# A change to a kernel

A Trainium2 kernel in Tile for eight cores. Each change is traced through the code before it is run; then its result is given, and at the end why.

## The inputs

From the reference program:

~~~python
D_MODEL = 1024
BATCH = 1
SEQ = 256
DEPTH = 1
D_MIX = D_MODEL
ATTN_WIDTH = D_MIX // 2
CONV_WIDTH = D_MIX - ATTN_WIDTH
N_HEADS = 8
HEAD_DIM = ATTN_WIDTH // N_HEADS
CONV_KERNEL = 31
MOBA_BLOCK = 256
MOBA_TOPK = 3
Q_CHUNK = 64
ROPE_THETA = 10000.0
D_FF = -(-8 * D_MODEL // (3 * 256)) * 256
EPS = 1e-6
D_IN = 3 * ATTN_WIDTH + 2 * CONV_WIDTH
kernel_name = "hymba_conformer_moba_swiglu"
_drawn_inputs = setup_float32
def setup_float32(seed: int = 0) -> dict:
    key = jax.random.key(0)
    ks = jax.random.split(key, 16)
    f32 = jnp.float32
    L = DEPTH
    def nrm(k, shape, scale):
        return jax.random.normal(k, shape, f32) * scale
    return {
        "x": jax.random.normal(ks[0], (BATCH, SEQ, D_MODEL), f32),
        "norm1_g": 1.0 + nrm(ks[1], (L, D_MODEL), 0.02),
        "w_in": nrm(ks[2], (L, D_MODEL, D_IN), D_MODEL ** -0.5),
        "glu_b": nrm(ks[3], (L, 2 * CONV_WIDTH), 0.02),
        "q_norm_g": 1.0 + nrm(ks[4], (L, HEAD_DIM), 0.02),
        "k_norm_g": 1.0 + nrm(ks[5], (L, HEAD_DIM), 0.02),
        "dw_w": nrm(ks[6], (L, CONV_KERNEL, CONV_WIDTH), CONV_KERNEL ** -0.5),
        "dw_b": nrm(ks[7], (L, CONV_WIDTH), 0.02),
        "conv_ln_g": 1.0 + nrm(ks[8], (L, CONV_WIDTH), 0.02),
        "conv_ln_b": nrm(ks[9], (L, CONV_WIDTH), 0.02),
        "w_out": nrm(ks[10], (L, D_MIX, D_MODEL), D_MIX ** -0.5),
        "norm2_g": 1.0 + nrm(ks[11], (L, D_MODEL), 0.02),
        "w_gate": nrm(ks[12], (L, D_MODEL, D_FF), D_MODEL ** -0.5),
        "w_up": nrm(ks[13], (L, D_MODEL, D_FF), D_MODEL ** -0.5),
        "w_down": nrm(ks[14], (L, D_FF, D_MODEL), D_FF ** -0.5),
    }
def setup_float32(seed=0):
    import zlib
    import numpy as np
    out = dict(_drawn_inputs(seed))
    spreads = {}
    factors = {'norm1_g': 4.977,
     'glu_b': 6.43,
     'q_norm_g': 8.0,
     'k_norm_g': 8.0,
     'dw_b': 9.299,
     'conv_ln_g': 19.186,
     'conv_ln_b': 19.161,
     'norm2_g': 4.096}
    for name, (base, spread) in spreads.items():
        noise = np.random.default_rng([zlib.crc32(name.encode()), seed]).standard_normal(out[name].shape)
        drawn = base * np.exp(spread * noise) if base else spread * noise
        out[name] = __import__('jax').numpy.asarray(drawn.astype(out[name].dtype))
    for name, factor in factors.items():
        out[name] = (out[name] * factor).astype(out[name].dtype)
    return out
def setup_inputs():
    return {k: jnp.asarray(v).astype(jnp.bfloat16) for k, v in setup_float32(0).items()}
~~~

## The kernel

This version passes the check below.

~~~python
import numpy as np
from concourse import mybir
import concourse.bass as bass
F32 = mybir.dt.float32
BF = mybir.dt.bfloat16
ALU = mybir.AluOpType
ACTF = mybir.ActivationFunctionType
AX = mybir.AxisListType
G = [list(range(8))]
ALLAX = ("core_a", "core_b", "hbm")
def input_shard_spec():
    return {
        "w_out": (None, None, ALLAX),
        "w_gate": (None, None, ALLAX),
        "w_up": (None, None, ALLAX),
        "w_down": (None, None, ALLAX),
        "dw_w": (None, None, ALLAX),
        "dw_b": (None, ALLAX),
        "conv_ln_g": (None, ALLAX),
        "conv_ln_b": (None, ALLAX),
        "norm2_g": (None, ALLAX),
    }
def _consts():
    pos = np.arange(256, dtype=np.float32)
    inv = (10000.0 ** (-np.arange(0, 64, 2, dtype=np.float32) / 64)).astype(np.float32)
    ang = pos[:, None] * inv[None, :]
    cos, sin = np.cos(ang), np.sin(ang)
    tab = np.stack([cos, -sin, sin], 1).reshape(2, 128, 3, 32).transpose(1, 0, 2, 3)
    return tab.reshape(128, 192)
def kernel(tc, ins, outs):
    nc = tc.nc
    cs_d = nc.inline_tensor(_consts(), name="c_cs")
    x = ins["x"][0]
    out = outs[0][0]
    w_in = ins["w_in"][0]
    sync = mybir.DependencyInfo(mybir.DependencyClass.Sync, mybir.DependencyReason.DATA)
    def after(later, earlier):
        tc.add_manual_dep(later.ins, earlier.ins.name, sync, reason="load placement")
    with tc.sbuf_pool(name="sb", bufs=1) as sb, tc.psum_pool(name="ps", bufs=1) as ps, \
            nc.allow_non_contiguous_dma(reason="column slices"):
        T = lambda shape, dt, name: sb.tile(shape, dt, name=name)
        def P(shape, dt, name, tag):
            return ps.tile(shape, dt, name=name, tag=tag, bufs=4 if tag == "mm" else 2)
        stg = [T([128, 9, 2], F32, f"stg{t}") for t in range(2)]
        SP = ((0, 64), (64, 64), (128, 128))
        mix = [T([128, 8, n], BF, f"mix{q}") for q, (_, n) in enumerate(SP)]
        h2 = [T([128, 8, 128], BF, f"h2_{t}") for t in range(2)]
        s2g = [T([128, 8, 1], F32, f"s2g{t}") for t in range(2)]
        ag = [[T([128, w, 128], BF, f"ag{t}{f}") for f, w in enumerate((8, 8, 6))] for t in range(2)]
        y = [T([128, 8, 128], BF, f"y{t}") for t in range(2)]
        shared = stg + s2g + mix + h2 + ag[0] + ag[1] + y
        xh = [T([128, 2, 512], BF, f"xh{c}") for c in range(2)]
        g1n = T([8, 128], BF, "g1n")
        win = [T([128, 8, 64], BF, f"win{b}") for b in range(5)]
        cs = T([128, 192], F32, "cs")
        gqk = T([128, 2, 64], BF, "gqk")
        dwn = T([31, 64], BF, "dwn")
        glun = T([2, 64], BF, "glun")
        dwbn = T([1, 64], BF, "dwbn")
        lnn = T([2, 64], BF, "lnn")
        g2n = T([1, 128], BF, "g2n")
        x_own = T([128, 2, 128], BF, "x_own")
        wout = T([128, 8, 128], BF, "wout")
        wg = T([128, 8, 352], BF, "wg")
        wu = T([128, 8, 352], BF, "wu")
        wd = T([128, 22, 128], BF, "wd")
        xr = x.rearrange("(t p) f -> p t f", p=128)
        wv = w_in.rearrange("(k p) (b f) -> p k b f", p=128, f=512)
        with tc.manual_schedule(), \
                tc.collective(replica_groups=G, shared_outs=[t[:] for t in shared], sems=15) as cc:
            *sem_st, sem_y0, sem_ya, sem_y1 = cc.sems
            sem_st, sem_q = sem_st[0:2], sem_st[2:]
            sem_m, sem_h, sem_s, sem_f = sem_q[0:3], sem_q[3:5], sem_q[5:3:-1], sem_q[6:10]
            def loads(items):
                done, todo, group = {}, [], []
                for k, (eng, tile, o, i) in enumerate(items):
                    if not isinstance(eng, tuple):
                        if group:
                            done[(s, 16 * len(group))] = group
                        s, group = tc.alloc_semaphore(f"ld_{tile.name}"), []
                    group.append(tile[:])
                    todo.append((eng[0] if isinstance(eng, tuple) else eng, o, i, s))
                done[(s, 16 * len(group))] = group
                with tc.tile_critical(done=done):
                    for eng, o, i, s in todo:
                        eng.dma_start(out=o, in_=i).then_inc(s, 16)
            def gather(dst, src, sem, pattern="R p f -> S p R f", **sizes):
                inc = cc.remote_dma_broadcast_einops(dst, src, remote_sem=sem, repeat=pattern, strict_dest=False,
                                                      sizes=sizes or None)
                cc.wait_inc(sem, inc, acquire=[dst])
            dum = T([128, 512], BF, "dum")
            nc.vector.memset(dum[:], 0.0)
            junk = T([1, 4], F32, "junk")
            nc.scalar.preload_act_table(ACTF.Exp)
            nc.scalar.dma_start(out=g1n[:], in_=ins["norm1_g"][0].rearrange("(k f) -> k f", f=128))
            for c in range(2):
                nc.sync.dma_start(out=xh[c][:], in_=xr[:, :, c * 512:(c + 1) * 512])
            nc.sync.dma_start(out=dwn[:], in_=ins["dw_w"][0])
            apid = nc.scalar.partition_id()
            for b in (4, 3):
                nc.scalar.dma_start(out=win[b][:], in_=wv[:, :, b, bass.ds(apid * 64, 64)])
            spid = nc.sync.partition_id()
            glu2 = ins["glu_b"][0].rearrange("(u f) -> u f", u=2)[:, bass.ds(spid * 64, 64)]
            wl = [(nc.sync, win[b], win[b][:], wv[:, :, b, bass.ds(spid * 64, 64)]) for b in range(3)]
            nc.sync.dma_start(out=glun[:], in_=glu2)
            nc.sync.dma_start(out=win[1][:], in_=wv[:, :, 1, bass.ds(spid * 64, 64)])
            loads(wl[0:1] + [((nc.sync,), dwbn, dwbn[:], ins["dw_b"][:, :])] + wl[2:3])
            nc.sync.dma_start(out=g2n[:], in_=ins["norm2_g"][:, :])
            for i, n in enumerate(("conv_ln_g", "conv_ln_b")):
                nc.sync.dma_start(out=lnn[i:i + 1, :], in_=ins[n][:, :])
            onesf = T([128, 128], F32, "ones")
            nc.gpsimd.memset(onesf[:], 1.0)
            ident = T([128, 128], BF, "ident")
            nc.gpsimd.affine_select(out=ident[:], in_=onesf[:], pattern=[[-1, 128]], compare_op=ALU.is_equal,
                                    fill=0.0, base=0, channel_multiplier=1)
            nc.gpsimd.dma_start(out=cs[:], in_=cs_d[:, :])
            for i, n in enumerate(("q_norm_g", "k_norm_g")):
                nc.gpsimd.dma_start(out=gqk[:, i, :], in_=ins[n][0].partition_broadcast(128))
            mask = T([128, 256], BF, "mask")
            nc.vector.memset(mask[:], 0.0)
            nc.gpsimd.affine_select(out=mask[:, 128:256], in_=mask[:, 0:128], pattern=[[-1, 128]],
                                    compare_op=ALU.is_ge, fill=-1e30, base=0, channel_multiplier=1)
            hsh = T([128, 288], BF, "hsh")
            nc.vector.memset(hsh[:, 0:30], 0.0)
            nc.vector.memset(hsh[:, 285:288], 0.0)
            for t in range(2):
                nc.vector.memset(stg[t][:, 8, 0:1], 0.0)
                nc.vector.memset(stg[t][:, 8, 1:2], 1e-6 / (2 ** 18 if t else 1))
            mhalf = T([128, 4], F32, "mhalf")
            nc.vector.memset(mhalf[:], -0.5)
            onecb = T([128, 1], BF, "onecb")
            nc.vector.memset(onecb[:], 1.0)
            onesr = T([1, 128], BF, "onesr")
            nc.vector.memset(onesr[:], 1.0)
            identf = T([128, 128], F32, "identf")
            nc.vector.tensor_copy(identf[:], ident[:])
            ident2 = T([128, 64], BF, "ident2")
            for h in range(2):
                hs = slice(64 * h, 64 * h + 64)
                nc.vector.tensor_copy(ident2[hs, :], ident[hs, hs])
            eps8 = T([128, 8], F32, "eps8")
            nc.vector.memset(eps8[:], 1e-6 / 8)
            warm = [0]
            def dummies(n, wp=None, tag="sm"):
                if wp is None:
                    warm[0] += 1
                    wp = P([128, 512], F32, f"warm{warm[0]}", tag)[:]
                for _ in range(n):
                    nc.tensor.matmul(wp, lhsT=dum[:, 0:128], rhs=dum[:, 0:wp.shape[-1]], start=True, stop=True)
            nc.sync.dma_start(out=x_own[:], in_=xr[:, :, bass.ds(spid * 128, 128)])
            wov = ins["w_out"][0].rearrange("(s r p) f -> s p r f", s=2, p=64)
            for s in range(2):
                nc.sync.dma_start(out=wout[64 * s:64 * s + 64], in_=wov[s])
            wgv = ins["w_gate"][0].rearrange("(k p) f -> p k f", p=128)
            wuv = ins["w_up"][0].rearrange("(k p) f -> p k f", p=128)
            nc.sync.dma_start(out=wg[:, 0:2], in_=wgv[:, 0:2])
            w0 = P([128, 512], F32, "w0", "mm")[:]
            dummies(5, w0)
            ssx = T([128, 2, 2], F32, "ssx")
            sqj = T([128, 2, 512], BF, "sqj")
            sqk = T([128, 2, 512], BF, "sqk")
            def squares(c):
                nc.scalar.activation(out=sqj[:, c], in_=xh[c][:, 0, :], func=ACTF.Square, scale=1.0 / 32,
                                     accum_out=ssx[:, 0, c:c + 1])
                nc.vector.scalar_tensor_tensor(out=sqk[:, c], in0=xh[c][:, 1, :], scalar=1.0 / 1024, in1=xh[c][:, 1, :],
                                               op0=ALU.mult, op1=ALU.mult, accum_out=ssx[:, 1, c:c + 1])
            g1p = P([128, 8], BF, "g1p", "sm")
            nc.tensor.transpose(g1p[:], g1n[:], ident[0:8, 0:8])
            sc1 = T([128, 8], F32, "sc1")
            xgT = T([128, 8, 256], BF, "xgT")
            xts = {}
            def xT(k):
                xts[k] = P([128, 2, 128], BF, f"xt{k}", {2: "sm", 3: "mm", 4: "mm", 5: "mm", 7: "sm"}.get(k, "xt"))[:]
                for t in range(2):
                    nc.tensor.transpose(xts[k][:, t, :], xh[k // 4][:, t, (k % 4) * 128:(k % 4) * 128 + 128], ident[:])
            def xev(k, eng):
                src = xts[k].rearrange("p t f -> p (t f)")
                if eng == "v":
                    nc.vector.tensor_scalar(out=xgT[:, k, :], in0=src, scalar1=sc1[:, k:k + 1], scalar2=None,
                                            op0=ALU.mult)
                else:
                    nc.scalar.activation(out=xgT[:, k, :], in_=src, func=ACTF.Copy, scale=sc1[:, k:k + 1])
            v1t = P([128, 16], F32, "v1t", "sm")
            v1p = v1t[:]
            squares(0)
            nc.vector.tensor_copy(sc1[:], g1p[:])
            xT(0)
            dummies(1, w0)
            for h in range(2):
                hs = slice(64 * h, 64 * h + 64)
                nc.tensor.matmul(v1t[hs, :], lhsT=dwn[:], rhs=ident[0:31, h:h + 31:2], start=True, stop=True)
            xT(1)
            xT(2)
            squares(1)
            xev(0, "v")
            sc2 = T([128, 16], F32, "sc2")
            nc.vector.tensor_scalar(out=sc2[:], in0=v1p, scalar1=0.5, scalar2=None, op0=ALU.mult)
            msx = T([128, 2], F32, "msx")
            nc.vector.scalar_tensor_tensor(out=msx[:], in0=ssx[:, :, 0], scalar=1e-6, in1=ssx[:, :, 1], op0=ALU.add,
                                           op1=ALU.add)
            rsx = T([128, 2], F32, "rsx")
            nc.gpsimd.tensor_tensor(out=rsx[:], in0=msx[:], in1=mhalf[:, 0:2], op=ALU.pow)
            dg = T([128, 16, 64], BF, "dg")
            def taps(eng, j0, j1):
                sh = [128, j1 - j0, 64]
                eng.tensor_tensor(out=dg[:, j0:j1], in0=ident2[:].unsqueeze(1).to_broadcast(sh),
                                  in1=sc2[:, j0:j1].unsqueeze(2).to_broadcast(sh), op=ALU.mult)
            xT(3)
            xev(1, "v")
            xT(4)
            xT(5)
            xev(2, "s")
            xev(3, "s")
            taps(nc.gpsimd, 5, 16)
            xT(6)
            xT(7)
            xev(4, "v")
            xev(5, "s")
            xev(6, "v")
            xev(7, "s")
            taps(nc.vector, 0, 5)
            rbp = P([128, 128], F32, "rbp", "sm")
            rbc = T([128, 128], F32, "rbc")
            ga = {u: P([128, 128], F32, f"ga{u}", "mm")[:] for u in (4, 3)}
            def glu(u, k):
                for t in range(2):
                    nc.tensor.matmul(ga[u][64 * t:64 * t + 64, :], lhsT=win[u][:, k, :],
                                     rhs=xgT[:, k, t * 128:(t + 1) * 128], start=(k == 0), stop=(k == 7))
            for k in range(5):
                glu(4, k)
            for t in range(2):
                nc.tensor.matmul(rbp[64 * t:64 * t + 64, :], lhsT=rsx[:, t:t + 1].to_broadcast([128, 64]),
                                 rhs=identf[:], start=True, stop=True)
            glu(4, 5)
            glu(4, 6)
            glu(4, 7)
            v1q = P([128, 2], F32, "v1q", "sm")
            for h in range(2):
                nc.tensor.matmul(v1q[64 * h:64 * h + 64, :], lhsT=glun[:], rhs=ident[0:2, 0:2], start=True, stop=True)
            for k in range(8):
                glu(3, k)
            nc.vector.tensor_copy(rbc[:], rbp[:])
            hgg, glb = (T([128, 1], F32, n) for n in ("hgg", "glb"))
            nc.scalar.mul(hgg[:], v1q[:, 1:2], 0.5)
            nc.scalar.copy(glb[:], v1q[:, 0:1])
            gsv = T([128, 128], F32, "gsv")
            nc.vector.tensor_tensor(out=gsv[:], in0=ga[4], in1=rbc[:], op=ALU.mult)
            th = T([128, 128], F32, "th")
            nc.scalar.activation(out=th[:], in_=gsv[:], func=ACTF.Tanh, scale=0.5, bias=hgg[:])
            asv = T([128, 128], F32, "asv")
            nc.vector.tensor_tensor(out=asv[:], in0=ga[3], in1=rbc[:], op=ALU.mult)
            th1 = T([128, 128], F32, "th1")
            nc.vector.tensor_scalar(out=th1[:], in0=th[:], scalar1=1.0, scalar2=None, op0=ALU.add)
            for t, o in ((0, 30), (1, 157)):
                hs = slice(64 * t, 64 * t + 64)
                nc.vector.scalar_tensor_tensor(out=hsh[hs, o:o + 128], in0=asv[hs], scalar=glb[hs], in1=th1[hs],
                                               op0=ALU.add, op1=ALU.mult)
            nc.vector.tensor_copy(hsh[64:128, 29:157], hsh[0:64, 30:158])
            nc.vector.tensor_copy(hsh[0:64, 158:286], hsh[64:128, 157:285])
            At = T([128, 2, 4, 32], F32, "At")
            Bt = T([128, 2, 2, 2, 32], F32, "Bt")
            tabs = cs[:, 0:192].rearrange("p (t c d) -> p t c d", t=2, c=3)
            g4 = gqk.rearrange("p i (s d) -> p (i s) d", s=2)
            nc.gpsimd.tensor_tensor(out=At[:], in0=tabs[:, :, 0, :].unsqueeze(2).to_broadcast([128, 2, 4, 32]),
                                    in1=g4.unsqueeze(1).to_broadcast([128, 2, 4, 32]), op=ALU.mult)
            for s in range(2):
                nc.gpsimd.tensor_tensor(out=Bt[:, :, :, s, :],
                                        in0=tabs[:, :, 1 + s, :].unsqueeze(2).to_broadcast([128, 2, 2, 32]),
                                        in1=gqk[:, :, 32 - 32 * s:64 - 32 * s].unsqueeze(1).to_broadcast([128, 2, 2, 32]),
                                        op=ALU.mult)
            qk = {i: P([128, 2, 64], F32, f"qk{i}", "mm")[:] for i in (1, 0)}
            for i in (1, 0):
                for t in range(2):
                    for k in range(8):
                        nc.tensor.matmul(qk[i][:, t, :], lhsT=xgT[:, k, t * 128:(t + 1) * 128], rhs=win[i][:, k, :],
                                         start=(k == 0), stop=(k == 7))
            v_ps = {}
            def value(t):
                v_ps[t] = P([128, 64], F32, f"v_ps{t}", "mm")[:]
                for k in range(8):
                    nc.tensor.matmul(v_ps[t], lhsT=xgT[:, k, t * 128:(t + 1) * 128], rhs=win[2][:, k, :],
                                     start=(k == 0), stop=(k == 7))
            s_ps = [P([128, 256], F32, f"s{t}", "mm") for t in range(2)]
            for t in range(2):
                n = 128 * (t + 1)
                nc.tensor.matmul(s_ps[t][:, 0:n], lhsT=ident[:], rhs=mask[:, 256 - n:256], start=True, stop=False)
            cv = [P([128, 64], F32, f"cv{t}", "xt")[:] for t in range(2)]
            for t in range(2):
                nc.tensor.matmul(cv[t], lhsT=onesr[:], rhs=dwbn[:], start=True, stop=False)
            for t in range(2):
                for j in range(16):
                    op = nc.tensor.matmul(cv[t], lhsT=hsh[:, 2 * j + 128 * t:2 * j + 128 * t + 128], rhs=dg[:, j, :],
                                          start=False, stop=(j == 15))
                    if j == (13, 15)[t]:
                        cvi = op
                for w, src, k0, k1 in (((wg, wgv, 2, 4),), ((wg, wgv, 4, 8), (wu, wuv, 0, 7)))[t]:
                    ld = nc.sync.dma_start(out=w[:, k0:k1], in_=src[:, k0:k1])
                    after(ld, cvi)
            sqd = T([128, 64], F32, "sqd")
            ssq = T([128, 2, 2], F32, "ssq")
            m1 = T([128, 2, 2, 64], F32, "m1")
            m2 = T([128, 2, 2, 2, 32], F32, "m2")
            m2f = m2[:].rearrange("p t i s d -> p t i (s d)")
            y4 = T([128, 2, 2], F32, "y4")
            r4 = T([128, 2, 2], F32, "r4")
            rk = T([128, 2, 64], F32, "rk")
            qkb = T([128, 2, 2, 64], BF, "qkb")
            def qk_squares(i):
                for t in range(2):
                    nc.scalar.activation(out=sqd[:], in_=qk[i][:, t, :], func=ACTF.Square, accum_out=ssq[:, i, t:t + 1])
            def qk_norm(i):
                return nc.vector.scalar_tensor_tensor(out=y4[:, i, :], in0=msx[:], scalar=64e-6, in1=ssq[:, i, :],
                                                      op0=ALU.mult, op1=ALU.add)
            def qk_pow(i):
                nc.gpsimd.tensor_tensor(out=r4[:, i, :], in0=y4[:, i, :], in1=mhalf[:, 0:2], op=ALU.pow)
            def rope_cos(i):
                return nc.vector.tensor_tensor(out=m1[:, :, i, :], in0=qk[i],
                                               in1=At[:, :, 2 * i:2 * i + 2, :].rearrange("p t s d -> p t (s d)"),
                                               op=ALU.mult)
            def rope_sin(i):
                qkh = qk[i].rearrange("p t (s d) -> p t s d", s=2)
                for s_ in range(2):
                    op = nc.vector.tensor_tensor(out=m2[:, :, i, s_, :], in0=qkh[:, :, 1 - s_, :],
                                                 in1=Bt[:, :, i, s_, :], op=ALU.mult)
                return op
            qk_squares(1)
            qk_squares(0)
            qk_norm(1)
            qk_pow(1)
            rope_cos(1)
            rope_sin(1)
            rope_cos(0)
            nc.vector.tensor_tensor(out=rk[:], in0=m1[:, :, 1, :], in1=m2f[:, :, 1, :], op=ALU.add)
            rope_sin(0)
            s4 = T([128, 2, 2], F32, "s4")
            csq = T([128, 2, 64], F32, "csq")
            cvs = T([128, 2, 64], F32, "cvs")
            for t in range(2):
                nc.scalar.activation(out=cvs[:, t, :], in_=cv[t], func=ACTF.Copy, scale=1.0 / 512,
                                     accum_out=s4[:, t, 0:1])
                nc.scalar.activation(out=csq[:, t, :], in_=cv[t], func=ACTF.Square,
                                           scale=512.0 ** -0.5 / (512.0 if t else 1.0),
                                           accum_out=s4[:, t, 1:2])
                gather(stg[t][:, 0:8], s4[:, t, :], sem_st[t])
            for t in range(2):
                nc.vector.tensor_scalar(out=qkb[:, t, 1, :], in0=rk[:, t, :], scalar1=r4[:, 1, t:t + 1], scalar2=8.0,
                                        op0=ALU.mult, op1=ALU.mult)
                nc.vector.tensor_tensor(out=qkb[:, t, 0, :], in0=m1[:, t, 0, :], in1=m2f[:, t, 0, :], op=ALU.add)
                if t == 0:
                    qk_norm(0)
                    qk_pow(0)
            wdv = ins["w_down"][0].rearrange("(p j) f -> p j f", j=22)
            v_sb = T([128, 2, 64], BF, "v_sb")
            qkT = [T([64, 2, 128], BF, f"qkT{t}") for t in range(2)]
            value(0)
            v2p = P([128, 4], F32, "v2p", "sm")
            nc.tensor.matmul(v2p[64:128, 0:2], lhsT=lnn[:], rhs=ident[0:2, 0:2], start=True, stop=True)
            nc.tensor.matmul(v2p[:, 3:4], lhsT=g2n[:], rhs=ident[0:1, 0:1], start=True, stop=True)
            hln = T([128, 2], F32, "hln")
            nc.scalar.mul(hln[64:128, :], v2p[64:128, 0:2], 0.5)
            g2 = T([128, 1], F32, "g2")
            nc.scalar.copy(g2[:], v2p[:, 3:4])
            for t in range(2):
                tq = P([64, 2, 128], BF, f"tq{t}", "sm")
                for i in range(2):
                    nc.tensor.transpose(tq[:, i, :], qkb[:, t, i, :], ident[:])
                nc.scalar.copy(qkT[t][:], tq[:])
            for t in range(2):
                for u in range(t + 1):
                    nc.tensor.matmul(s_ps[t][:, u * 128:u * 128 + 128], lhsT=qkT[t][:, 0, :], rhs=qkT[u][:, 1, :],
                                     start=False, stop=(u == t))
            value(1)
            nm = T([128, 2], F32, "nm")
            bs = T([128, 2], F32, "bs")
            smx = T([128, 2], F32, "smx")
            rc = T([128, 2], BF, "rc")
            pe = T([128, 3, 128], BF, "pe")
            pev = lambda tl, t: tl[:, t:2 * t + 1, :].rearrange("p b f -> p (b f)")
            def rowmax(t):
                nc.vector.tensor_reduce(out=nm[:, t:t + 1], in_=s_ps[t][:, 0:128 * (t + 1)], axis=AX.X, op=ALU.max,
                                        negate=True)
            def bias(t):
                nc.vector.tensor_tensor(out=bs[:, t:t + 1], in0=nm[:, t:t + 1], in1=r4[:, 0, t:t + 1], op=ALU.mult)
            def expo(t):
                nc.scalar.activation(out=pev(pe, t), in_=s_ps[t][:, 0:128 * (t + 1)], func=ACTF.Exp,
                                     scale=r4[:, 0, t:t + 1], bias=bs[:, t:t + 1], accum_out=smx[:, t:t + 1])
            mus = T([128, 2, 2], F32, "mus")
            ve = T([128, 2], F32, "ve")
            rl = T([128, 2], F32, "rl")
            m1s = T([128, 1], F32, "m1s")
            def moments(t):
                nc.vector.tensor_reduce(out=mus[:, t, :], in_=stg[t][:].rearrange("p r a -> p a r"), axis=AX.X, op=ALU.add)
            def variance(t, m):
                nc.vector.scalar_tensor_tensor(out=ve[:, t:t + 1], in0=m, scalar=m, in1=mus[:, t, 1:2],
                                               op0=ALU.mult, op1=ALU.subtract, reverse1=True)
                nc.gpsimd.tensor_tensor(out=rl[:, t:t + 1], in0=ve[:, t:t + 1], in1=mhalf[:, 0:1], op=ALU.pow)
            moments(0)
            nc.vector.tensor_scalar(out=v_sb[:, 0, :], in0=v_ps[0], scalar1=rsx[:, 0:1], scalar2=None, op0=ALU.mult)
            variance(0, mus[:, 0, 0:1])
            moments(1)
            rowmax(0)
            nc.scalar.mul(m1s[:], mus[:, 1, 0:1], 1.0 / 512)
            z = T([128, 2, 64], BF, "z")
            zA, zB = ([P([128, 128], F32, f"z{n}{t}", ("sm", "xt")[t]) for t in range(2)] for n in "AB")
            pt = T([128, 3, 128], BF, "pt")
            tz = T([128, 2, 128], F32, "tz")
            yh = T([128, 2, 128], F32, "yh")
            co = T([128, 2, 128], BF, "co")
            at_sb = T([64, 2, 128], BF, "at_sb")
            H = slice(64, 128)
            def zT(t):
                for zz in (zB, zA):
                    nc.tensor.matmul(zz[t][64:128, :], lhsT=z[:, t, :], rhs=ident[:], start=True, stop=True)
            def tanh(t):
                nc.scalar.activation(out=tz[H, t, :], in_=zA[t][H, :], func=ACTF.Tanh, scale=hln[H, 0:1],
                                     bias=hln[H, 1:2])
            def affine(t):
                nc.vector.tensor_scalar(out=yh[H, t, :], in0=zB[t][H, :], scalar1=hln[H, 0:1], scalar2=hln[H, 1:2],
                                        op0=ALU.mult, op1=ALU.add)
            def conv_out(t):
                return nc.vector.scalar_tensor_tensor(out=co[H, t, :], in0=tz[H, t, :], scalar=1.0, in1=yh[H, t, :],
                                                      op0=ALU.add, op1=ALU.mult)
            def probs(t):
                ptp = [P([128, 128], BF, f"ptp{t}{b}", "mm") for b in range(t + 1)]
                for b in range(t + 1):
                    nc.tensor.transpose(ptp[b][:], pe[:, t + b, :], ident[:])
                return ptp
            at = {}
            def attend(t):
                at[t] = P([64, 128], F32, f"attn{t}", "mm")[:]
                for b in range(t + 1):
                    nc.tensor.matmul(at[t], lhsT=v_sb[:, b, :], rhs=pt[:, t + b, :], start=(b == 0), stop=(b == t))
            rcb = T([64, 2, 128], F32, "rcb")
            def recip(t):
                with nc.allow_low_precision(reason="the divided values are rounded to bf16 as well"):
                    nc.vector.reciprocal(rc[:, t:t + 1], smx[:, t:t + 1])
            def spread(t, copy):
                rcp = P([64, 128], F32, f"rcp{t}", "mm")
                nc.tensor.matmul(rcp[:], lhsT=rc[:, t:t + 1].to_broadcast([128, 64]), rhs=ident[:], start=True, stop=True)
                return lambda: copy(rcb[:, t, :], rcp[:])
            def ratio(t):
                nc.vector.tensor_tensor(out=at_sb[:, t, :], in0=at[t], in1=rcb[:, t, :], op=ALU.mult)
            def norm(t):
                eng, src, mean = (nc.gpsimd, cvs[:, 1, :], m1s[:]) if t else (nc.vector, cv[0], mus[:, 0, 0:1])
                eng.tensor_scalar(out=z[:, t, :], in0=src, scalar1=mean, scalar2=rl[:, t:t + 1], op0=ALU.subtract,
                                  op1=ALU.mult)
            def part(q):
                p0, n = SP[q]
                return slice(p0 % 128, p0 % 128 + n), p0 // 128
            xo = [P([128, n], F32, f"xo{q}", "mm" if q == 2 else "sm")[:] for q, (_, n) in enumerate(SP)]
            def own(q):
                nc.tensor.matmul(xo[q], lhsT=x_own[:, part(q)[1], :], rhs=ident[:, part(q)[0]], start=True, stop=False)
            variance(1, m1s[:])
            bias(0)
            expo(0)
            norm(0)
            norm(1)
            rowmax(1)
            dummies(1, zB[0][:])
            dummies(1, zA[0][:])
            zT(0)
            ptp0 = probs(0)
            recip(0)
            bias(1)
            tanh(0)
            expo(1)
            spread0 = spread(0, nc.vector.tensor_copy)
            nc.scalar.activation(out=v_sb[:, 1, :], in_=v_ps[1], func=ACTF.Copy, scale=rsx[:, 1:2])
            affine(0)
            nc.vector.tensor_copy(pt[:, 0, :], ptp0[0][:])
            dummies(3, zA[1][:])
            attend(0)
            spread0()
            ld = nc.sync.dma_start(out=wu[:, 7:8], in_=wuv[:, 7:8])
            after(ld, conv_out(0))
            ratio(0)
            zT(1)
            ptp1 = probs(1)
            recip(1)
            own(0)
            own(1)
            tanh(1)
            spread1 = spread(1, nc.scalar.copy)
            nc.scalar.copy(pt[:, 1, :], ptp1[0][:])
            affine(1)
            nc.vector.tensor_copy(pt[:, 2, :], ptp1[1][:])
            spread1()
            conv_out(1)
            attend(1)
            dummies(2, zA[1][:])
            ratio(1)
            def pos(tile, q):
                p0, n = SP[q]
                return tile[:, p0 // 128, p0 % 128:p0 % 128 + n]
            def mix_send(q, conv):
                src = pos(co[H] if conv else at_sb, q)
                inc = cc.remote_dma_broadcast_einops(mix[q][H if conv else slice(0, 64)], src, remote_sem=sem_m[q],
                                                     repeat="R p f -> S p R f", strict_dest=False)
                if not conv:
                    cc.wait_inc(sem_m[q], 2 * inc, acquire=[mix[q][:]])
            mix_send(0, True)
            mix_send(0, False)
            mix_send(1, True)
            mix_send(1, False)
            mix_send(2, True)
            mix_send(2, False)
            x2g = T([128, 2, 128], BF, "x2g")
            x2s = T([128, 2, 128], BF, "x2s")
            x2b = T([128, 2, 128], BF, "x2b")
            s2 = T([128, 2], F32, "s2")
            def norm2(t):
                sp2 = P([128, 1], F32, f"sp2{t}", "sm" if t else "xt")
                nc.tensor.matmul(sp2[:], lhsT=x2s[:, t, :], rhs=onecb[:], start=True, stop=True)
                op = nc.vector.tensor_copy(s2[:, t:t + 1], sp2[:])
                inc = cc.remote_dma_broadcast_einops(s2g[t][:], s2[:, t:t + 1], remote_sem=sem_s[t],
                                                     repeat="R p f -> S p R f", strict_dest=False)
                cc.wait_inc(sem_s[t], (1 + t) * inc, acquire=[s2g[t][:]] + [h2[1][:]] * t)
                return op
            x2n = T([128, 2, 128], F32, "x2n")
            def project(q):
                for r in range(8):
                    nc.tensor.matmul(xo[q], lhsT=wout[:, r, :], rhs=mix[q][:, r, :], start=False, stop=(r == 7))
                nc.vector.tensor_scalar(out=pos(x2g, q), in0=xo[q], scalar1=g2[:], scalar2=None, op0=ALU.mult)
                half = part(q)[1]
                sem = sem_h[half]
                inc = cc.remote_dma_broadcast_einops(h2[half][:, :, part(q)[0]], pos(x2g, q), remote_sem=sem,
                                                     repeat="R p f -> S p R f", strict_dest=False)
                if q == 1:
                    cc.wait_inc(sem, 2 * inc, acquire=[h2[half][:]])
                nc.scalar.activation(out=pos(x2s, q), in_=xo[q], func=ACTF.Square)
            project(0)
            project(1)
            nc.scalar.activation(out=junk[:, 1:2], in_=tz[64:65, 1, 0:1], func=ACTF.Silu)
            own(2)
            dummies(2, tag="mm")
            s2i = norm2(0)
            ld = nc.sync.dma_start(out=wd[:, 0:8], in_=wdv[:, 0:8])
            after(ld, s2i)
            for q in range(2):
                nc.vector.tensor_copy(pos(x2b, q), xo[q])
            project(2)
            nc.scalar.copy(pos(x2b, 2), xo[2])
            def residual(t):
                xn = P([128, 128], F32, f"xn{t}", "mm" if t else "sm")
                nc.tensor.matmul(xn[:], lhsT=x2b[:, t, :], rhs=ident[:], start=True, stop=True)
                nc.scalar.copy(x2n[:, t, :], xn[:])
            FF = ((0, 8), (8, 8), (16, 6))
            gup, agi = {}, {}
            sil = T([128, 2, 352], F32, "sil")
            act = T([128, 2, 352], BF, "act")
            actT = T([128, 2, 3, 128], BF, "actT")
            wq = [w.rearrange("p k (q j) -> p k q j", j=22) for w in (wg, wu)]
            r2 = T([128, 2], F32, "r2")
            def gu(t, c, a, mid=None):
                j0, w = FF[c]
                gup[t, c, a] = P([128, 512], F32, f"gu{t}{c}{a}", "mm" if c else "xt")[:, 0:16 * w].rearrange(
                    "p (q j) -> p q j", j=w)
                for r in range(8):
                    nc.tensor.matmul(gup[t, c, a], lhsT=h2[t][:, r, :], rhs=wq[a][:, r, :, j0:j0 + w],
                                     start=(r == 0), stop=(r == 7))
                    if r == 5 and mid:
                        mid()
            def piece(t, f):
                j0, w = FF[f]
                fs = slice(16 * j0, 16 * (j0 + w))
                o, a = (v[:, t, fs].rearrange("p (q j) -> p q j", j=w) for v in (sil, act))
                nc.scalar.activation(out=o, in_=gup[t, f, 0], func=ACTF.Silu, scale=r2[:, t:t + 1])
                nc.vector.scalar_tensor_tensor(out=a, in0=gup[t, f, 1], scalar=r2[:, t:t + 1],
                                               in1=o, op0=ALU.mult, op1=ALU.mult)
            def turn(t, f):
                j0, w = FF[f]
                m = 16 * w
                tp = P([128, 128], BF, f"tp{t}{f}", "sm")
                nc.tensor.transpose(tp[0:m, :], act[:, t, 16 * j0:16 * (j0 + w)], ident[:])
                nc.vector.tensor_copy(actT[0:m, t, f, :], tp[0:m, :])
                sem = sem_f[0] if t == 0 else sem_f[1 + f]
                agi[sem] = agi.get(sem, 0) + cc.remote_dma_broadcast_einops(
                    ag[t][f][:], actT[0:m, t, f, :], remote_sem=sem, repeat="R (q j) f -> S (R q) j f",
                    sizes=dict(q=16, j=w), strict_dest=False)
                if (t, f) == (0, 2):
                    cc.wait_inc(sem, agi[sem], acquire=[a[:] for a in ag[0]])
                elif t == 1:
                    cc.wait_inc(sem, agi[sem], acquire=[ag[t][f][:]])
            def down(t, f, mid=None):
                if f == 0:
                    dn[t] = P([128, 128], F32, f"dn{t}", "xt")[:]
                j0, w = FF[f]
                for j in range(w):
                    if j == 3 and mid:
                        mid()
                    nc.tensor.matmul(dn[t], lhsT=ag[t][f][:, j, :], rhs=wd[:, j0 + j, :], start=(j0 + j == 0),
                                     stop=(j0 + j == 21))
            dn = {}
            ob = T([128, 2, 128], BF, "ob")
            ms2 = T([128, 2], F32, "ms2")
            ms8 = T([128, 2, 8], F32, "ms8")
            def row_scale(t):
                nc.vector.scalar_tensor_tensor(out=ms8[:, t, :], in0=s2g[t][:].rearrange("p r o -> p (r o)"),
                                               scalar=1.0 / 1024, in1=eps8[:], op0=ALU.mult, op1=ALU.add,
                                               accum_out=ms2[:, t:t + 1])
                nc.gpsimd.tensor_tensor(out=r2[:, t:t + 1], in0=ms2[:, t:t + 1], in1=mhalf[:, 0:1], op=ALU.pow)
            def late():
                s2i = norm2(1)
                for j0, j1 in ((8, 16), (16, 22)):
                    ld = nc.sync.dma_start(out=wd[:, j0:j1], in_=wdv[:, j0:j1])
                    after(ld, s2i)
            residual(0)
            row_scale(0)
            gu(0, 0, 0)
            gu(0, 0, 1, late)
            piece(0, 0)
            row_scale(1)
            gu(0, 1, 0)
            gu(0, 1, 1)
            piece(0, 1)
            gu(0, 2, 0, lambda: turn(0, 0))
            gu(0, 2, 1)
            turn(0, 1)
            piece(0, 2)
            gu(1, 0, 0)
            gu(1, 0, 1, lambda: turn(0, 2))
            piece(1, 0)
            gu(1, 1, 0)
            gu(1, 1, 1, lambda: turn(1, 0))
            piece(1, 1)
            gu(1, 2, 0)
            gu(1, 2, 1)
            turn(1, 1)
            piece(1, 2)
            down(0, 0)
            down(0, 1, lambda: turn(1, 2))
            residual(1)
            down(0, 2)
            nc.vector.tensor_tensor(out=ob[:, 0, :], in0=dn[0], in1=x2n[:, 0, :], op=ALU.add)
            gather(y[0][:], ob[:, 0, :], sem_y0)
            nc.sync.dma_start(out=out[0:128, :], in_=y[0][:].rearrange("p r f -> p (r f)"))
            for f in range(3):
                down(1, f)
            nc.vector.tensor_tensor(out=ob[:, 1, :], in0=dn[1], in1=x2n[:, 1, :], op=ALU.add)
            for u, sem in enumerate((sem_ya, sem_y1)):
                us = slice(64 * u, 64 * u + 64)
                gather(y[1][us], ob[us, 1, :], sem)
            for u in range(2):
                us = slice(64 * u, 64 * u + 64)
                (nc.sync if u else nc.gpsimd).dma_start(out=out[128 + 64 * u:192 + 64 * u, :], in_=y[1][us].rearrange("p r f -> p (r f)"))
~~~

## The check

Each version is built for the chip and then run in the instruction-level simulator with its race detector on. The run must end, and the outputs must be finite and agree with the reference within bounds. A version can fail by a data race, a semaphore race, a deadlock, NaN or inf, wrong values, a read of memory that it has not written, or a refusal by the build. The simulator fills memory that was never written with NaN and refuses most reads of bytes that still belong to an earlier tile. Tile gives a tile its slot at its first write; tiles of one tag take their slots in the order in which the code first writes them, while other ready work may be reordered; a deadlock over slots is found when the kernel is built. The race detector takes semaphore waits and drains, with what follows from them, as order. Queue order serves between TensorE's matmuls and transposes, except in the row-tile case below; on another engine it does not order a compute instruction's write after an earlier compute instruction's read, whatever the distance. It also counts as data races, when nothing orders them, two engines on one PSUM bank and 32-partition quadrant, reads included; two matmuls from different row tiles of one tiling mode into one bank and quadrant; and two Pool instructions in which different Q7 cores both read or both write the same 16 partitions, the cores being counted from each operand's start partition. A wait on an engine's compute instruction covers its earlier compute instructions. Most reads of SBUF or PSUM bytes last written under another tensor's name are refused, padding included.

## Change 1, to the kernel above

~~~diff
--- before.py
+++ after.py
@@ -1,6 +1,8 @@
 import numpy as np
 from concourse import mybir
 import concourse.bass as bass
+from concourse.libnrt import PhysicalAddress, get_dma_mask_from_physical
+from concourse.replica_groups import logical_to_physical_core_id
 F32 = mybir.dt.float32
 BF = mybir.dt.bfloat16
 ALU = mybir.AluOpType
@@ -67,8 +69,8 @@
         xr = x.rearrange("(t p) f -> p t f", p=128)
         wv = w_in.rearrange("(k p) (b f) -> p k b f", p=128, f=512)
         with tc.manual_schedule(), \
-                tc.collective(replica_groups=G, shared_outs=[t[:] for t in shared], sems=15) as cc:
-            *sem_st, sem_y0, sem_ya, sem_y1 = cc.sems
+                tc.collective(replica_groups=G, shared_outs=[t[:] for t in shared], sems=14) as cc:
+            *sem_st, sem_y0, sem_y1 = cc.sems
             sem_st, sem_q = sem_st[0:2], sem_st[2:]
             sem_m, sem_h, sem_s, sem_f = sem_q[0:3], sem_q[3:5], sem_q[5:3:-1], sem_q[6:10]
             def loads(items):
@@ -110,6 +112,7 @@
                 nc.sync.dma_start(out=lnn[i:i + 1, :], in_=ins[n][:, :])
             onesf = T([128, 128], F32, "ones")
             nc.gpsimd.memset(onesf[:], 1.0)
+            nc.gpsimd.memset(y[1][:], 0.0)
             ident = T([128, 128], BF, "ident")
             nc.gpsimd.affine_select(out=ident[:], in_=onesf[:], pattern=[[-1, 128]], compare_op=ALU.is_equal,
                                     fill=0.0, base=0, channel_multiplier=1)
@@ -637,9 +640,15 @@
             for f in range(3):
                 down(1, f)
             nc.vector.tensor_tensor(out=ob[:, 1, :], in0=dn[1], in1=x2n[:, 1, :], op=ALU.add)
-            for u, sem in enumerate((sem_ya, sem_y1)):
-                us = slice(64 * u, 64 * u + 64)
-                gather(y[1][us], ob[us, 1, :], sem)
-            for u in range(2):
-                us = slice(64 * u, 64 * u + 64)
-                (nc.sync if u else nc.gpsimd).dma_start(out=out[128 + 64 * u:192 + 64 * u, :], in_=y[1][us].rearrange("p r f -> p (r f)"))
+            for arm in tc.SwitchCoreId([mybir.EngineType.Pool]):
+                rank = arm.logical % 8
+                phys = [logical_to_physical_core_id(arm.logical - rank + r, arm.node_id_4) for r in range(8)]
+                pa = PhysicalAddress.from_phys(phys[0])
+                masks = [get_dma_mask_from_physical(p, phys[0]) for p in phys]
+                for r in range(8):
+                    if r == rank:
+                        cc.remote_dma(y[1][:, r, :], ob[:, 1, :], remote_sem=sem_y1, pid=pa.pnc, routing_id=pa.rid,
+                                      dma_engine_mask=masks[r])
+                if rank == 0:
+                    cc.wait_inc(sem_y1, sum(bin(m).count("1") for m in masks), acquire=[y[1][:]])
+            nc.sync.dma_start(out=out[128:256, :], in_=y[1][:].rearrange("p r f -> p (r f)"))
~~~

### Trace

1. Hunks in order.
 - Imports: three physical-core helpers.
 - `sems=14` with `*sem_st, sem_y0, sem_y1 = cc.sems`: one semaphore fewer, `sem_ya` gone.
 - `nc.gpsimd.memset(y[1][:], 0.0)`: a new Pool write to all of `y[1]`, bf16, [128, 8, 128], in SBUF.
 - Tail: two `gather` broadcasts into the halves of `y[1]` and two output DMAs become a per-core switch on Pool. It holds one `cc.remote_dma` per core, a wait only in the arm with `rank == 0`, and one sync DMA of `y[1]` to `out[128:256, :]`.
 - No PSUM tag or bank is touched.

2. Semaphore split. Before, 15 sems gave 12 to the starred name and 3 to the tail. Now 14 gives 12 and 2. `sem_st[0:2]` takes 2 and `sem_q` keeps 10, so `sem_q[0:3]`, `[3:5]`, `[5:3:-1]` and `[6:10]` are unchanged. `sem_ya` had one user, in the deleted loop. The counts agree.

3. The memset as an instruction. Pool writes SBUF, which the engine may do, with 1024 bf16 elements per partition. `y[1]` was already allocated as `T([128, 8, 128], BF, f"y{t}")`, so space does not grow. Its Pool neighbours are `memset(onesf)` and the `affine_select` that writes `ident`. All three start at partition 0, so no two different Q7 cores write the same 16 partitions.

4. Question: can a peer's write into rank 0's `y[1]` land before or during rank 0's memset? A peer sends `ob[:, 1, :]`, which adds `dn[1]`, which consumes `ag[1][f]` gathered from all cores. Those go back through `h2` to `mix`, and `project` runs `for r in range(8)` over `mix[q][:, r, :]`, including rank 0's part. On rank 0 that part comes after `identf` and the transposes, which read `ident`. `ident` is written by a Pool compute instruction after the memset, and a wait on an engine's compute instruction covers its earlier compute instructions. The memset therefore precedes rank 0's first mix send, which precedes every peer's last send. The chain orders the pair.

5. The switch, by hand. Rank 0: `rank = 0`, `phys` lists eight cores, and `pa` names core 0. At `r = 0` it sends `ob[:, 1, :]` to `y[1][:, 0, :]` on itself. Rank 3: only `r == 3` sends, to `y[1][:, 3, :]`, again with `pid=pa.pnc, routing_id=pa.rid`, so on core 0. Rank 7 sends to `y[1][:, 7, :]` on core 0. The eight destinations are disjoint, source and slice are both [128, 128] bf16, and column block r matches the old order `R p f -> S p R f`.

6. The wait. Each send carries `masks[r]`, and rank 0 waits for `sum(bin(m).count("1") for m in masks)`, the total number of mask engines over all eight senders. If each mask engine posts +1, the full count means that every sender has finished. The Trainium skill describes each participating engine's +1 for ordinary DMAs; the body of `remote_dma` is not printed, so its increment is not settled here. No smaller total is waited on, so a partial arrival cannot satisfy it. On ranks 1 to 7 `sem_y1` is neither incremented nor awaited, so nothing there hangs.

7. Question: is rank 0's output DMA ordered after the arrivals? The wait has `acquire=[y[1][:]]`, and the later `nc.sync.dma_start(out=out[128:256, :], in_=y[1]...)` reads that tile. The dependency tracker sees an acquire followed by a read, so a cross-engine wait follows, provided it carries across the arms; how the switch joins is not printed. The source `ob[:, 1, :]` is written by VectorE before the switch, a tracked dependency.

8. Question: what does the output DMA read on rank 3? The writers of rank 3's `y[1]` are the memset of 0.0 and nothing else, because every remote write names `phys[0]`. Rank 3's own block goes to core 0 too. The DMA after the switch is unconditional, so rank 3 stores zeros into rows 128 to 255 of its `out`. The same holds for ranks 1, 2 and 4 to 7. Rows 0 to 127 still come from `gather(y[0][:], ob[:, 0, :], sem_y0)`, which broadcasts to all cores.

9. Does that store count as a NaN or an unwritten read? No: all 128 partitions and 8 × 128 columns were set to zero under the name `y[1]`, so the read is of written, finite bytes. It is finite data of the wrong content. The reference rows 128 to 255 are x plus two branch contributions, of order one or more, far from zero.

10. Does any line restrict the result to core 0? `out = outs[0][0]` is the full [256, 1024] output on every core, and `input_shard_spec` shards inputs only. Nothing printed gives outputs a spec or says that only one core's copy is compared. The check says that the outputs must agree with the reference. The comparison across cores is an unseen line.

11. Remaining places: the old `us` halves each had their own semaphore and DMA, and their waits went with the deleted `gather` calls. No wait is left orphaned. `y[0]` and `sem_y0` are untouched.

12. Weighing. The ordering of memset against remote writes closes through the mix exchange, and rank 0's data is complete if the count is as written. The certain consequence on every schedule is that seven of eight cores store zeros in the lower half of the output. If every core's output is compared, that gives wrong, finite values. A pass remains possible if only core 0's copy is compared. Lesser risks are the unseen increment of `remote_dma` and the join of the switch. The forecast is wrong values.

Verdict before the run: it gives wrong values (chance of passing: 36 in 100).

### Result

The version passed the check.

## Why change 1 passed

A near version read memory that it had not written, or went out of bounds:

~~~text
concourse.bass_interp.WorkerFailure: Worker process crashed during simulation: 2 (exit code 1), 3 (exit code 1), 4 (exit code 1), 5 (exit code 1), 6 (exit code 1), 7 (exit code 1)
Worker 2 raised RuntimeError: Attempt to read data for sbuf tensor y1_116 (id: 22) accessed memory that's uninitialized
(The other workers' errors are in this exception's `raised`, and on stderr.)
~~~

From that version to this one:

~~~diff
--- before.py
+++ after.py
@@ -113,4 +113,5 @@
             onesf = T([128, 128], F32, "ones")
             nc.gpsimd.memset(onesf[:], 1.0)
+            nc.gpsimd.memset(y[1][:], 0.0)
             ident = T([128, 128], BF, "ident")
             nc.gpsimd.affine_select(out=ident[:], in_=onesf[:], pattern=[[-1, 128]], compare_op=ALU.is_equal,
~~~

The place most likely to break is the unconditional `nc.sync.dma_start(out=out[128:256, :], in_=y[1][:]...)`. Every send goes to `phys[0]`, so on the other seven cores no gather fills `y[1]`. The near version lacks only `nc.gpsimd.memset(y[1][:], 0.0)`, and its workers 2 to 7 stop on an uninitialized read of `y1_116`; that DMA is the only line that reads `y[1]`. Worker 1 is not named in the message. The memset gives those bytes a writer under the same name, so the read is legal. The deciding rule is the check's refusal of unwritten reads, shown by the message.

The zero fill must not erase a peer's block on core 0. It stands before the `affine_select` into `ident` on Pool, core 0's transposes read `ident`, and core 0's mix sends follow from them. A peer's `ob` needs data descended from those sends, so the fill is earlier.

On core 0 the acquire on `y[1][:]` holds the output DMA until the announced sum over all eight masks. The other cores store zeros in `out[128:256, :]`. Since the run passed, those copies were evidently not held to the reference; that only core 0's copy counts is likely, inferred from the result.

On a chip. No chip run of this version is shown, and a pass in the simulator leaves that open.

The trace in hindsight. Step 8 traced the zeros on seven cores correctly, and step 9 found what the memset is for. The error is in step 12, which rested the verdict on "If every core's output is compared", although step 10 had called that comparison an unseen line. The printed code pointed the other way: every send names `phys[0]`, `cc.wait_inc` stands under `rank == 0`, and the fill by `memset` makes the remaining copies readable without making them right. That is the pattern of a result collected on one core, and it deserved more weight than the assumption that eight copies are compared.

Step 6 is also partly wrong. It says that on ranks 1 to 7 `sem_y1` is "neither incremented nor awaited". The join pads the arms that announce less up to the largest total, so the output DMA after the switch waits for that total there too, and the padding is why it does not hang. Nor does rank 0's `wait_inc` itself hold Pool; it makes later accesses to `y[1]` wait.

To carry over. When a broadcast is turned into a gather onto one core, list on the other cores every later read of the destination and its local writer. Check too that a fill added for them is ordered before the peers' writes on the receiving core.
